# A change to a kernel

A Trainium2 kernel in raw Bass. Each change is traced through the code before it is run; then its result is given, and at the end why.

## The inputs

From the reference program:

~~~python
D_MODEL = 2048
BATCH = 1
SEQ = 256
DEPTH = 1
MIX_WIDTH = D_MODEL
FOURIER_WIDTH = MIX_WIDTH // 2
N_FOURIER_GROUPS = 4
FOURIER_GROUP_DIM = FOURIER_WIDTH // N_FOURIER_GROUPS
ATTN_WIDTH = MIX_WIDTH - FOURIER_WIDTH
HEAD_DIM = 128
N_HEADS = ATTN_WIDTH // HEAD_DIM
WINDOW_DILATIONS = ((128, 1), (512, 4), (2048, 16))
D_FF = 4 * D_MODEL
IN_WIDTH = FOURIER_WIDTH + 3 * ATTN_WIDTH
RMS_EPS = 1e-6
CTX_LEN = 256
GRID_W = 64
N_DIR = 2
MIX_WIDTH_2 = D_MODEL
GLA_HEADS = 4
GLA_WIDTH = MIX_WIDTH_2 // 2
GLA_DV = GLA_WIDTH // GLA_HEADS
GLA_DK = GLA_DV // 2
GLA_LR = 16
GLA_NORMALIZER = 16.0
MLSTM_HEADS = 4
MLSTM_WIDTH = MIX_WIDTH_2 - GLA_WIDTH
MLSTM_DV = MLSTM_WIDTH // MLSTM_HEADS
MLSTM_DK = MLSTM_DV // 2
CHUNK = 64
D_FF_2 = 128 * ((8 * D_MODEL // 3 + 127) // 128)
CONV_K = 3
EPS = 1e-6
PROJ_WIDTH = sum(PROJ_SIZES)
PROJ_SPLITS = tuple(int(s) for s in np.cumsum(PROJ_SIZES)[:-1])
_drawn_inputs = setup_inputs
def setup_inputs(seed=0):
    out = dict(first_inputs(seed))
    for name, value in second_inputs(seed + 1).items():
        if name != "x":
            out[name + "_2"] = value
    return out
def setup_inputs(seed=0):
    import zlib
    import numpy as np
    out = dict(_drawn_inputs(seed))
    spreads = {}
    factors = {'norm_mix_g': 3.703,
     'b_mod_2': 2.698,
     'gla_g_norm_2': 3.257,
     'mlstm_g_norm_2': 4.619,
     'conv_b_2': 23.508,
     'norm_mlp_g': 3.173,
     'g_norm2_2': 3.252}
    for name, (base, spread) in spreads.items():
        noise = np.random.default_rng([zlib.crc32(name.encode()), seed]).standard_normal(out[name].shape)
        drawn = base * np.exp(spread * noise) if base else spread * noise
        out[name] = __import__('jax').numpy.asarray(drawn.astype(out[name].dtype))
    for name, factor in factors.items():
        out[name] = (out[name] * factor).astype(out[name].dtype)
    return out
~~~

## The kernel

This version passes the check below. Parts that the changes do not touch are left out, as marked.

~~~python
import numpy as np
import concourse.bass as bass
from concourse import mybir
from contextlib import ExitStack
F32 = mybir.dt.float32
F32R = mybir.dt.float32r
U8 = mybir.dt.uint8
ALU = mybir.AluOpType
ACT = mybir.ActivationFunctionType
AX = mybir.AxisListType
P = 128
TOK = 256
TC = TOK // P
D = 2048
KD = D // P
# ... lines 16 to 32 left out
NBLK = 512
# ... lines 34 to 142 left out
class Chain:
    def __init__(self, eng, sem, base=0):
        self.eng, self.sem, self.base, self.k = eng, sem, base, 0
    def link(self, ins):
        self.k += 1
        ins.then_inc(self.sem, 1)
        self.eng.wait_ge(self.sem, self.base + self.k)
def turns(eng, p, body, after_first=None, at_cut=None):
    body(0, 0)
    if after_first is not None:
        after_first()
    cuts = p.cuts()
    for part in range(len(cuts) - 1):
        if part and at_cut is not None:
# ... lines 157 to 160 left out
def program(nc, t_in, gates_out, out):
# ... lines 162 to 164 left out
    with ctx:
        cur = [16512]
        def at(name, shape, dt, offset=None):
            size = int(np.prod(shape[1:])) * (1 if dt == U8 else 4)
            if offset is None:
# ... lines 170 to 178 left out
        u0 = cur[0]
        u2 = at("u2", [P, KD, 2, TOK], F32R)
        uhi, ulo = u2[:, :, 0, :], u2[:, :, 1, :]
# ... lines 182 to 193 left out
        K = 1024
        colA = at("colA", [P, 6, KD], F32, 229344 - 640)
        astat = at("astat", [P, NH, 8], F32, 229344 - 256)
        diag0 = at("diag0", [P, TC, P], F32, Z - 1024)
        def z_at(name, shape, dt, off, in_u=False):
            size = int(np.prod(shape[1:])) * 4
            if in_u:
                assert off + size <= 32 * K
                return at(name, shape, dt, u0 + off)
            assert Z + off + size <= 229344 - 640, (name, Z + off + size - 229344)
            return at(name, shape, dt, Z + off)
# ... lines 205 to 208 left out
        lev_in = z_at("lev_in", [P, 2 * LEVELS * P], F32, 60 * K)
        re = z_at("re", [P, 2, TOK], F32, 68 * K)
        qk = z_at("qk", [P, 2, 512], F32, 70 * K)
        bias = z_at("bias", [P, 512], F32, 74 * K)
        lg = z_at("lg", [P, 2, TC, TOK], F32, 76 * K)
        pT = z_at("pT", [P, 2, 2, TOK], F32, 80 * K)
        sqx = z_at("sqx", [P, TC, D], F32, 0)
        tpv = z_at("tpv", [P, 2, 512], F32, 24 * K)
        tpy = z_at("tpy", [P, 2, 512], F32, 48 * K)
        ahi = z_at("ahi", [P, 16, TOK], F32R, 0)
        alo = z_at("alo", [P, 16, TOK], F32R, 16 * K)
        rl = z_at("rl", [P, 1024], F32, 72 * K)
        sq = z_at("sq", [P, 1024], F32, 76 * K)
        c_all = z_at("c_all", [P, D], F32, 62 * K)
        cc_all = z_at("cc_all", [P, D], F32, 52 * K)
        c_all2 = z_at("c_all2", [P, D], F32, 74 * K)
# ... lines 225 to 237 left out
        LA = z_at("LA", [P, 2064], F32, 48 * K)
# ... lines 239 to 264 left out
        XX = z_at("XX", [P, 2, H, TOK], F32, 16 * K, True)
# ... lines 266 to 275 left out
        WW = at("WW", [P, 2, TC, TOK], F32, whi0 + 24 * K)
# ... lines 277 to 285 left out
        PSA = ctx.enter_context(nc.psum_tensor("PSA", [P, 8, 512], F32))
# ... lines 287 to 296 left out
        u_ready = sem("u_ready")
# ... lines 298 to 302 left out
        sumsq, varr, stdd, diag_done, tp_ready, tp_val, tp_hi = (sem(n) for n in (
            "sumsq", "varr", "stdd", "diag_done", "tp_ready", "tp_val", "tp_hi"))
# ... lines 305 to 337 left out
        WITH_SHIFT = [2, 3, 5]
# ... lines 339 to 369 left out
        def tp_banks(j):
            if j == 4:
                return (6, 7, 6, 7, 4, 5, 6, 7)
            return ((4, 5, 6, 7) if j == 2 else (2, 3, 5, 7)) * 2
        block = ctx.enter_context(nc.Block())
        @block.sync
        def _(sp):
# ... lines 377 to 447 left out
            def extra(p):
# ... lines 449 to 463 left out
                if p.name == "inC":
                    sp.wait_ge(sq_part, 16)
                    load(blr[:, :, :], t_in["b_lr"].partition_broadcast(P), "bl")
                    sp.wait_ge(tp_ready, 24)
# ... lines 468 to 488 left out
        @block.tensor
        def _(pe):
# ... lines 491 to 516 left out
            def narrow(x, part):
                if part == 0:
# ... lines 519 to 521 left out
                    pe.wait_ge(u_ready, 24 + 8 * x)
                    for k in range(KD):
                        mm = product(PSA[0:32, 4, 0:TOK], wsh[:, k, :], wsl[:, k, :], uhi[:, k, :], ulo[:, k, :], k == 0, k == KD - 1)
                    mm.then_inc(B["nar_ready"], 1)
                elif part == 1:
# ... lines 527 to 539 left out
            def stream(p, u0=None, a0=None, between={}):
                def body(i, part):
                    first = isinstance(i, int) and i == 0
                    for b in range(p.blocks):
                        nblk = p.blk0 + b + i * p.blocks
                        b0 = p.bank(b)
                        new = first and b == 0
                        for t in range(p.per_block):
                            if t == 0 and not (isinstance(nblk, int) and nblk < 2):
                                pe.wait_ge(acc_free, nblk - 1)
                            if new and u0 is not None:
                                if p.kind == "tok":
                                    pe.wait_ge(u_ready, u0 + t + 1)
                                elif t < 2:
                                    pe.wait_ge(u_ready, u0 + 4 * t + 4)
                            if new and a0 is not None:
                                per = 4 if p.name.startswith("dn1") else 2
                                pe.wait_ge(a_ready, a0 + (min(2 * t + 2, p.k) + per - 1) // per)
                            wh, wl = weights(p, i, b, t)
                            if p.kind == "tok":
                                xh, xl = (ahi, alo) if p.name.startswith("dn") else (uhi, ulo)
                                for kk in range(2):
                                    k = 2 * t + kk
                                    if k >= p.k:
                                        continue
                                    for tt in range(TC):
                                        c = slice(kk * 512, kk * 512 + 512)
                                        s_ = slice(tt * P, (tt + 1) * P)
                                        mm = product(PSA[:, b0 + tt, :], xh[:, k, s_], xl[:, k, s_], wh[:, c], wl[:, c], k == 0, k == p.k - 1)
                            else:
                                f, half = t // 2, t % 2
                                both, main = PSA[:, b0 + f, :], PSA[:, b0 + f, 0:TOK]
                                chunks = [(8 * half + kk, slice(kk * P, (kk + 1) * P)) for kk in range(8)]
                                if half:
                                    for k, c in chunks:
                                        pe.matmul(main, wl[:, c], uhi[:, k, :], start=False, stop=False)
                                for k, c in chunks:
                                    mm = pe.matmul(both, wh[:, c], u_pair[:, k, :], start=k == 0, stop=k == KD - 1)
                                if not half:
                                    for k, c in chunks:
                                        mm = pe.matmul(main, wl[:, c], uhi[:, k, :], start=False, stop=False)
                            mm.then_inc(tile_used, 1)
                            if first and (b, t) in between:
                                between[b, t]()
                turns(pe, p, body)
            def transposes(j, ns):
                banks = tp_banks(j)
                for n in ns:
                    if n == 0 and j != 4:
                        pe.wait_ge(diag_done, 2 * [0, 1, 2, 3, None, 4][j] + 2)
                    elif j == 4 and n % 2 == 0:
                        pe.wait_ge(B["y_done"], n // 2 + 1)
                    if n == 0 and j == 4:
                        pe.wait_ge(mini_done, BY["out2"].unit0)
                    if j == 4 and n in (2, 3):
                        pe.wait_ge(u_ready, 8 * j + n - 1)
                    if n >= 4:
                        pe.wait_ge(u_ready, 8 * j + n - 3)
                    for kk in range(2):
                        for t in range(TC):
                            k = 2 * n + kk
                            if j == 4:
                                src = zl[:, t, 2 + k // 4, (k % 4) * P:(k % 4 + 1) * P]
                            elif j == 2:
                                src = xc[:, t, k * P:(k + 1) * P]
                            else:
                                src = h[:, t, k * P:(k + 1) * P]
                            dst = PSA[:, banks[n], kk * TOK + t * P:kk * TOK + (t + 1) * P]
# ... lines 608 to 611 left out
                    mm.then_inc(tp_ready, 1)
# ... lines 613 to 617 left out
            stream(BY["in1"], u0=0, between=rest_of_transposes(BY["in1"], 0))
# ... lines 619 to 912 left out
        def _(act):
# ... lines 914 to 923 left out
            def evacuate(p, i, b):
# ... lines 925 to 933 left out
                if p.name in SUMMED:
                    act.wait_ge(h_part, PARTED.index(p.name) * 4 + nb + 1)
# ... lines 936 to 938 left out
                if p.kind == "feat":
# ... lines 940 to 946 left out
                    AF(low, PSA[:, b0:b0 + p.main // 2, TOK:2 * TOK], ACT.Copy).then_inc(low_copied, 1)
                if p.evac == "up1":
# ... lines 949 to 954 left out
                    AF(ahi[:, :, :].rearrange("p (n f) t -> p n (f t)", f=4)[:, nb, :], sq[:, :], ACT.Copy).then_inc(a_hi, 1)
# ... lines 956 to 960 left out
            def gated_high(p, i, b):
# ... lines 962 to 968 left out
                AF(dst, sv[:, 0:w, :], ACT.Copy).then_inc(a_hi, 1)
# ... lines 970 to 974 left out
            def split(p, i, b, t):
# ... lines 976 to 980 left out
                AF(whi[:, n % SLOTS, 0:w], raw[:, n % SLOTS, 0:w], ACT.Copy).then_inc(hi_done, 1)
            def mod_rows(bank, g, used):
# ... lines 983 to 985 left out
                AF(modrow[:, :], PSA[:, bank, 0:UW], ACT.Copy).then_inc(row_done, 1)
            def low_rank(x):
                act.wait_ge(B["nar_ready"], x + 1)
                AF(glrT[:, :], PSA[0:32, 4, 0:TOK], ACT.Copy).then_inc(B["glr_done"], 1)
# ... lines 990 to 1044 left out
            def deviation(s):
                if s in SUMMED.values():
                    act.wait_ge(varr, list(SUMMED.values()).index(s) + 1)
# ... lines 1048 to 1050 left out
            def sum_squares(s, src):
                for t in range(TC):
                    if src is h:
                        act.wait_ge(ld[f"x{t}"], 16)
                    elif t:
                        act.wait_ge(sumsq, s + t)
                    AF(junk[:, :] if src is xc else sqx[:, t, :], src[:, t, :], ACT.Square, accum_out=stat[:, s, t:t + 1]).then_inc(sumsq, 1)
                deviation(s)
            def transposes_hi(j, A, Bc, ns=range(8)):
                banks = tp_banks(j)
                for n in ns:
                    act.wait_ge(tp_ready, 8 * j + n + 1)
                    if A is None:
                        ins = AF(uhi[:, 2 * n:2 * n + 2, :], PSA[:, banks[n], :], ACT.Copy)
                    else:
                        for kk in range(2):
                            k = 2 * n + kk
                            ins = AF(uhi[:, k, :], PSA[:, banks[n], kk * TOK:(kk + 1) * TOK], ACT.Identity,
                                     scale=A[:, k:k + 1], bias=Bc[:, k:k + 1] if Bc is not None else 0.0)
                    ins.then_inc(tp_hi, 1)
            def shift(n, who):
                return modT[:, n * KD:(n + 1) * KD, who]
# ... lines 1073 to 1079 left out
            def mix1():
                for s in range(NH + 3):
                    if s < NG:
# ... lines 1083 to 1085 left out
                        AF(AB[:, s % 2, 0, :], PSA[:, 0, :], ACT.Copy).then_inc(fa_act, 1)
                    g = s - 1
                    if 0 <= g < NG:
# ... lines 1089 to 1091 left out
                        AF(re[:, :, :], PSA[:, 2, :], ACT.Copy).then_inc(fb_done, 1)
                    g = s - 2
                    if 0 <= g < NG:
                        act.wait_ge(fc_ready, g + 1)
                        AF(uhi[:, 2 * g:2 * g + 2, :], PSA[:, 3, :], ACT.Copy).then_inc(fc_hi, 1)
                    if s < NH:
# ... lines 1098 to 1100 left out
                        AF(qk[:, s % 2, :], PSA[:, 4, :], ACT.Copy).then_inc(qk_done, 1)
# ... lines 1102 to 1108 left out
                    if 0 <= hd < NH:
# ... lines 1110 to 1112 left out
                        AF(pT[:, hd % 2, :, :], PSA[:, 6, :], ACT.Copy).then_inc(pt_done, 1)
                    hd = s - 3
                    if 0 <= hd < NH:
                        act.wait_ge(o_ready, hd + 1)
                        AF(uhi[:, 8 + hd, :], PSA[:, 7, 0:TOK], ACT.Copy).then_inc(o_hi, 1)
                    if 6 <= s < 10:
                        split(BY["out1"], 0, 0, s - 6)
            def norm_mlp():
                deviation(1)
                transposes_hi(1, v_("g_mlp"), None)
            def norm_2():
                deviation(5)
                transposes_hi(5, colA[:, 5, :], shift(3, 0))
            def narrow_split():
                act.wait_ge(ld["ws"], 16)
                AF(wsh[:, :, :], wsr[:, :, :], ACT.Copy).then_inc(B["ws_split"], 1)
            def states_rows(u):
                mod_rows(STATE_BANKS[u], BY["states"].unit0 + u, BY["states"].seq0 + UNIT * (u + 1))
            def context_states():
                act.wait_ge(B["suf_ready"], 1)
                for n in range(4):
# ... lines 1134 to 1138 left out
                for n in range(4):
                    act.wait_ge(B["st_ready"], n + 1)
                    AF(S0[:, n // 2, 2 * (n % 2):2 * (n % 2) + 2, :], PSA[:, n, :], ACT.Copy).then_inc(B["st_done"], 1)
                states_rows(3)
                states_rows(4)
                for n in range(8):
                    act.wait_ge(B["cn_ready"], n + 1)
                    AF(CN[:, n // 4, n % 4, :], PSA[:, 4 + n % 2, 0:DV + 2], ACT.Copy).then_inc(B["cn_done"], 1)
                states_rows(5)
            def heads2():
# ... lines 1149 to 1168 left out
                AF(bT[:, 0, :, :], PSA[:, 6:8, :], ACT.Copy).then_inc(B["cum_done"], 1)
                act.wait_ge(B["gqt_ready"], 1)
                AF(gqT[:, :, :], PSA[:, 0:2, :], ACT.Copy, scale=DK ** -0.5).then_inc(B["gqt_act"], 1)
                decays(0)
                act.wait_ge(B["cum_ready"], 2)
                AF(bT[:, 1, :, :], PSA[:, 4:6, :], ACT.Copy).then_inc(B["cum_done"], 1)
                for m in range(2 * LEVELS - 1):
# ... lines 1176 to 1183 left out
                    if m == 4:
                        act.wait_ge(B["mt_ready"], 1)
                        AF(mqT[:, :, :], PSA[:, 0:2, :], ACT.Copy).then_inc(B["mt_act"], 1)
# ... lines 1187 to 1192 left out
                for n in range(4):
                    act.wait_ge(B["go_ready"], n + 1)
                    AF(zl[:, n // 2, 6 * (n % 2), :], PSA[:, (2 if n // 2 else 6) + n % 2, :], ACT.Copy).then_inc(B["go_done"], 1)
# ... lines 1196 to 1231 left out
            for n in range(4):
                ctx_norm[1, 4 + n] = lambda n=n: transposes_hi(2, colA[:, 2, :], shift(0, 1), (2 * n, 2 * n + 1))
# ... lines 1234 to 1243 left out
            for p in STREAMS:
                rest, over = over, {}
                if before is not None and before.evac == "up2":
                    for d, piece in parts(before).items():
# ... lines 1248 to 1250 left out
                        elif d > 1:
# ... lines 1252 to 1263 left out
                elif p.name == "up1_0":
                    first = {p.lead - 1: lambda: (flush(), norm_mlp())}
                elif p.name == "inC":
                    first = {p.lead - 1: flush, p.lead: lambda: deviation(3)}
                elif p.name == "out1":
                    first = {-1: lambda: (flush(), silu_rows(), root_table(1))}
                elif p.name == "inL":
                    first = {t: lambda ns=ns: transposes_hi(3, colA[:, 3, :], shift(0, 0), ns) for t, ns in HOOKS.items()}
                    first[-1] = flush
                elif p.name == "out2":
                    first = {-1: flush}
                elif p.name == "dn2_2":
                    first = {p.lead - 1: lambda: (flush(), root_table(2))}
                else:
                    first = {p.lead - 1: flush}
                stream(p, first, between.get(p.name, {}), early={"out1": 4, "out2": 6}.get(p.name, 0), rest=rest)
                before = p
            at_once(before)
            deviation(6)
# ... lines 1283 to 1288 stand in the diff
            def mod_adds(bank, g):
                dve.wait_ge(mini_ready, g + 1)
                g += UNIT_COL // 2
                bm = v_("b_mod").rearrange("p (n c) -> p n c", c=2)[:, g, :]
                TT(modT[:, :, :].rearrange("p (n c) w -> p n c w", c=2)[:, g, :, :],
                   PSA[:, bank, UW:UW + 4].rearrange("p (c w) -> p c w", w=2), bm.unsqueeze(2).broadcast_to([P, 2, 2]),
                   ALU.add).then_inc(mini_done, 1)
            TT, TS, STT, CP = dve.tensor_tensor, dve.tensor_scalar, dve.scalar_tensor_tensor, dve.tensor_copy
            def evacuate(p, i, b):
# ... lines 1298 to 1301 left out
                if p.evac == "res":
                    dve.wait_ge(tile_used, end)
                    hb = h[:, :, :].rearrange("p t (n c) -> p t n c", c=512)[:, :, nb, :]
                    if p.name in PARTED:
                        TT(hb[:, 0, :], PSA[:, b0, :], hb[:, 0, :], ALU.add).then_inc(h_part, 1)
                        TT(hb[:, 1, :], PSA[:, b0 + 1, :], hb[:, 1, :], ALU.add).then_inc(acc_free, 1)
                    else:
                        TT(hb, PSA[:, b0:b0 + 2, :], hb, ALU.add).then_inc(acc_free, 1)
                if p.evac == "gres":
# ... lines 1311 to 1315 left out
                    for t in range(TC):
                        ins = TT(gtmp[:, t, :], PSA[:, b0 + t, :], gb, ALU.mult)
                    ch.link(ins)
                    if p.name in PARTED:
                        TT(hb[:, 0, :], gtmp[:, 0, :], hb[:, 0, :], ALU.add).then_inc(h_part, 1)
                        TT(hb[:, 1, :], gtmp[:, 1, :], hb[:, 1, :], ALU.add).then_inc(acc_free, 1)
                    else:
                        TT(hb, gtmp[:, :, :], hb, ALU.add).then_inc(acc_free, 1)
                    if p.name == "dn2_2":
                        dve.wait_ge(acc_free, p.blk0 + nb + 1)
                        dve.wait_ge(h_part, PARTED.index(p.name) * 4 + nb + 1)
                        if nb == 0:
                            dve.wait_ge(ld["gf"], 32)
                        cols = slice(nb * NBLK, (nb + 1) * NBLK)
                        TT(hg[:, :, cols], h[:, :, cols], gfin[:, cols].unsqueeze(1).broadcast_to([P, TC, NBLK]), ALU.mult).then_inc(evac_step, 1)
                if p.evac == "up1":
                    dve.wait_ge(tile_used, end)
                    dve.wait_ge(low_copied, F0[p.name] + nb + 1)
                    TT(rl[:, :].rearrange("p (f t) -> p f t", f=4), PSA[:, b0:b0 + 4, 0:TOK], sq[:, :].rearrange("p (f t) -> p f t", f=4), ALU.add).then_inc(acc_free, 1)
                if p.evac == "up2":
# ... lines 1336 to 1338 left out
                    TT(gv[:, 0:2 * w, :], PSA[:, b0:b0 + 2 * w, 0:TOK], vlow[:, 0:2 * w, :], ALU.add).then_inc(acc_free, 1)
                    dve.wait_ge(acc_free, p.blk0 + nb + 1)
                    taps(p, i, b, (4, 0, 1))
            def taps(p, i, b, which):
# ... lines 1343 to 1350 left out
                for tap in which:
                    if tap != 4:
                        dve.wait_ge(evac_step, E0[p.name] + steps(p) * nb + order.index(tap))
                    dr, dc = tap // 3 - 1, tap % 3 - 1
                    ro = slice(max(0, -dr), 4 - max(0, dr))
                    ri = slice(max(0, dr), 4 + min(0, dr))
                    co = slice(max(0, -dc), 64 - max(0, dc))
                    ci = slice(max(0, dc), 64 + min(0, dc))
                    for n in range(w):
                        if tap == 4:
                            last = TS(cvv[n], gate[n], cwv[:, ck + n, 4:5], cbv[:, ck + n, :], ALU.mult, ALU.add)
                        else:
                            last = STT(cvv[n][:, ro, co], gate[n][:, ri, ci], cwv[:, ck + n, tap:tap + 1], cvv[n][:, ro, co], ALU.mult, ALU.add)
                    last.then_inc(evac_step if tap < 8 else cv_done, 1)
            def gate_times_value(p, i, b):
# ... lines 1366 to 1368 left out
                TT(sv[:, 0:w, :], gv[:, :, :].rearrange("p (n w) t -> p n w t", w=2)[:, 0:w, 1, :], sl[:, 0:w, :], ALU.mult).then_inc(sv_done, 1)
            def gated_low(p, i, b):
# ... lines 1371 to 1379 left out
                TT(dl, sv[:, 0:w, :], dh, ALU.subtract).then_inc(a_ready, 1)
# ... lines 1381 to 1390 left out
            def evacuate_low(p, i, b):
# ... lines 1392 to 1394 left out
                TT(alo[:, :, :].rearrange(f4, f=4)[:, nb, :], sq[:, :], ahi[:, :, :].rearrange(f4, f=4)[:, nb, :],
                   ALU.subtract).then_inc(a_ready, 1)
            def split(p, i, b, t):
# ... lines 1398 to 1402 left out
                TT(wlo[:, n % SLOTS, 0:w], raw[:, n % SLOTS, 0:w], whi[:, n % SLOTS, 0:w], ALU.subtract).then_inc(lo_done, 1)
            def mod_sum(p, i, b, j, who, vectors):
# ... lines 1405 to 1416 left out
                ins = STT(slot[:, :] if last else mod_junk[:, :], slot[:, :], 1.0, by[:, :], ALU.mult, ALU.mult, accum_out=modT[:, col, who:who + 1])
                ins.then_inc(mod_used if last else mod_half, 1)
# ... lines 1419 to 1432 left out
            def gates_mid(x):
                dve.wait_ge(ld["bl"], 16)
                dve.wait_ge(B["dec_ready"], x + 1)
                for t in range(TC):
                    ins = TT(LA[:, t * 1024:(t + 1) * 1024], PSA[:, 4 + 2 * t:6 + 2 * t, :], blr[:, :, :], ALU.add)
                ins.then_inc(B["dec_done"], 1)
            def gates_end(x):
                dve.wait_ge(B["abs_done"], x + 1)
                STT(LA[:, :], LA[:, :], 0.0, TM[:, :], ALU.min, ALU.subtract).then_inc(B["gate_done"], 1)
                dve.wait_ge(B["gate_done"], x + 1)
                for z in range(2):
                    ins = CP(gm[:, :, z, 1, 4 * z:4 * z + 4], LAf[:, :, z, :])
                ins.then_inc(B["gm_done"], 1)
            def stream(p, first, between={}, early=0, rest={}):
                def body(i, part):
                    for b in range(p.blocks):
                        for t in range(p.per_block):
# ... lines 1450 to 1455 left out
                            if t - (p.lead - 1) in parts(p):
# ... lines 1457 to 1459 left out
                                elif isinstance(i, int) and i == 0:
# ... lines 1461 to 1472 left out
                            if p.with_mods(i, part):
                                for j, (_, vectors, ops) in enumerate(p.mods):
                                    if t in ops:
                                        mod_sum(p, i, b, j, ops.index(t), vectors)
# ... lines 1477 to 1480 left out
            def summed(s):
                c = list(SUMMED.values()).index(s)
                dve.wait_ge(sq_part, 8 * (c + 1))
                dve.tensor_reduce(stat[:, s, 0:2], part[:, :, :], axis=AX.X, op=ALU.add).then_inc(varr, 1)
# ... lines 1485 to 1487 left out
            def diagonals(s, where):
                for t in range(TC):
                    TS(where[:, t, :], ident, stat[:, s, 2 + t:3 + t], None, ALU.mult).then_inc(diag_done, 1)
            def transposes_lo(j, A, Bc, ns=range(8)):
                buf = tpy if j == 2 else tpv
                banks = tp_banks(j)
                v0 = 8 * WITH_SHIFT.index(j) if Bc is not None else 0
                def shifted(n):
                    dve.wait_ge(tp_val, v0 + n + 1)
                    for kk in range(2):
                        k = 2 * n + kk
                        ins = TS(ulo[:, k, :], buf[:, n % 2, kk * TOK:(kk + 1) * TOK], Bc[:, k:k + 1], None, ALU.add)
                    ins.then_inc(u_ready, 1)
                for n in ns:
                    dve.wait_ge(tp_hi, 8 * j + n + 1)
                    if Bc is not None and n >= 2:
                        dve.wait_ge(u_ready, 8 * j + n - 1)
                    if A is None:
                        TT(ulo[:, 2 * n:2 * n + 2, :], PSA[:, banks[n], :], uhi[:, 2 * n:2 * n + 2, :], ALU.subtract).then_inc(u_ready, 1)
                        continue
                    for kk in range(2):
                        k = 2 * n + kk
                        cols = slice(kk * TOK, (kk + 1) * TOK)
                        dst = ulo[:, k, :] if Bc is None else buf[:, n % 2, cols]
                        ins = STT(dst, PSA[:, banks[n], cols], A[:, k:k + 1], uhi[:, k, :], ALU.mult, ALU.subtract)
                    if Bc is None:
                        ins.then_inc(u_ready, 1)
                        continue
                    ins.then_inc(tp_val, 1)
                    if n > ns[0]:
# ... lines 1518 to 1523 stand in the diff
                return colA[:, n, :]
            def shift(n, who):
                return modT[:, n * KD:(n + 1) * KD, who]
            def start():
                dve.memset(cst[:, 2 * KD:63], 0.0)
# ... lines 1529 to 1532 left out
            def mix1():
                dve.wait_ge(ld["cb"], 32)
                for s in range(NH + 3):
                    if s == 0:
                        ch.link(STT(bias[:, :], cB("dist"), -(2.0 ** (-8.0 / NH)), cB("logcount"), ALU.mult, ALU.add))
# ... lines 1538 to 1543 left out
                    if 0 <= g < NG:
                        dve.wait_ge(fc_hi, g + 1)
                        TT(ulo[:, 2 * g:2 * g + 2, :], PSA[:, 3, :], uhi[:, 2 * g:2 * g + 2, :], ALU.subtract).then_inc(fc_lo, 1)
                    hd = s - 1
                    if 0 <= hd < NH:
# ... lines 1549 to 1551 left out
                        L = lg[:, hd % 2, :, :]
                        ch.link(STT(L, PSA[:, 5, :], DH ** -0.5, bias[:, :], ALU.mult, ALU.add))
                        dve.tensor_reduce(astat[:, hd, 0:2], L, axis=AX.X, op=ALU.max, negate=True).then_inc(neg_max, 1)
                        if hd + 1 < NH:
                            ch.link(STT(bias[:, :], cB("dist"), -(2.0 ** (-8.0 * (hd + 2) / NH)), cB("logcount"), ALU.mult, ALU.add))
                        dve.wait_ge(exp_done, 2 * hd + 2)
                        ch.link(dve.reciprocal(astat[:, hd, 4:6], astat[:, hd, 2:4]))
                        for t in range(TC):
                            ins = TS(lg[:, hd % 2, t, :], lg[:, hd % 2, t, :], astat[:, hd, 4 + t:5 + t], None, ALU.mult)
                        ins.then_inc(prob_done, 1)
                    hd = s - 3
                    if 0 <= hd < NH:
                        dve.wait_ge(o_hi, hd + 1)
                        TT(ulo[:, 8 + hd, :], PSA[:, 7, 0:TOK], uhi[:, 8 + hd, :], ALU.subtract).then_inc(o_lo, 1)
                    if 6 <= s < 10:
                        split(BY["out1"], 0, 0, s - 6)
            def final(s, after, ts=range(TC)):
                dve.wait_ge(ld["gf"], 16)
                for t in ts:
                    STT(h[:, t, :], h[:, t, :], stat[:, s, 2 + t:3 + t], gfin1[:, :], ALU.mult, ALU.mult).then_inc(after, 1)
            def narrow_split():
                dve.wait_ge(B["ws_split"], 1)
                TT(wsl[:, :, :], wsr[:, :, :], wsh[:, :, :], ALU.subtract).then_inc(B["ws_low"], 1)
# ... lines 1575 to 1579 left out
            def gate_rows_sum(x, rows, bank):
# ... lines 1581 to 1583 left out
                ch.link(dve.tensor_tensor_scan(rows[:, 2, :], rows[:, 1, :], rows[:, 3, :], 0.0, ALU.add, ALU.add))
            def context_states():
                for n in range(4):
                    z, t = n // 2, n % 2
                    dve.wait_ge(B["suf_exp"], n + 1)
                    TT(KE[:, n, :], KE[:, n, :], zc[:, t, 0, :], ALU.mult).then_inc(B["ke_done"], 1)
# ... lines 1590 to 1593 left out
                ch.link(TS(rows[:, 4, :], rows[:, 2, :], -1.0, end, ALU.mult, ALU.add))
                ch.link(TT(rows[:, 4, :], rows[:, 4, :], rows[:, 0, :], ALU.add))
                ch.link(dve.tensor_reduce(mctx[:, 0:1], rows[:, 4, :], axis=AX.X, op=ALU.max))
                ch.link(TT(mctx[:, 0:1], mctx[:, 0:1], end, ALU.max))
                TS(mctx[:, 1:2], mctx[:, 0:1], -1.0, None, ALU.mult).then_inc(B["w_arg"], 1)
# ... lines 1599 to 1601 left out
                ch.link(TS(wcol[:, :, :, :], PSA[:, 7, 0:32].rearrange("p (z t e) -> p z t e", z=2, t=TC), DK ** -0.5, None, ALU.mult))
                for n in range(4):
                    z, t = n // 2, n % 2
                    TT(WK[:, n, :].rearrange("p (e k) -> p e k", e=H), zc[:, t, 1, :].rearrange("p (e k) -> p e k", e=H),
                       wcol[:, z, t, 4 * z:4 * z + 4].unsqueeze(2).broadcast_to([P, H, DK]), ALU.mult).then_inc(B["wk_done"], 1)
                for u in (2, 3, 4):
                    mod_adds(STATE_BANKS[u], BY["states"].unit0 + u)
            def heads2():
                heads = BY["heads"]
                STf = ST[:, :, :, :].rearrange("p e t j -> p (e t) j")
                def from_mid(m):
# ... lines 1613 to 1623 left out
                    TT(out_, b_, at_mid.broadcast_to(list(out_.shape)), ALU.subtract).then_inc(B["e_sub"], 1)
                def weigh(m):
# ... lines 1626 to 1629 left out
                    for second in range(2):
                        src = gqT if second != z else gkT
                        ins = TT(half_blocks(XX[:, m % 2, :, :], L, m % 2)[second], half_blocks(src[:, :, :], L, m % 2)[second],
                                 half_blocks(EEs[m % 2], L, m % 2)[second], ALU.mult)
                    ins.then_inc(B["qe_done"], 1)
# ... lines 1635 to 1646 left out
                def from_start(z):
# ... lines 1648 to 1650 left out
                    TT(qB[:, z, :, :], gqT[:, :, :], qB[:, z, :, :], ALU.mult).then_inc(B["qb_done"], 1)
                def keys_to_end(z):
                    dve.wait_ge(B["kt_exp"], z + 1)
                    k_ = kte1 if z else kte
                    TT(k_[:, :], k_[:, :], zl[:, z, 6, :], ALU.mult).then_inc(B["kt_done"], 1)
                def first_state(z):
                    dve.wait_ge(B["s1_ready"], z + 1)
                    for hd in range(H):
                        ins = STT(S1[z][:, hd, :], S0[:, z, hd, :], ebend[:, z, hd:hd + 1],
                                  PSA[:, hd // 2, (hd % 2) * DV:(hd % 2 + 1) * DV], ALU.mult, ALU.add)
                    ins.then_inc(B["s1_done"], 1)
                def row_chain(part):
# ... lines 1663 to 1667 left out
                    elif part == 2:
                        TS(rows2[:, 9, :], rows2[:, 4, :], -1.0, None, ALU.mult)
                        TT(rows2[:, 8, :], rows2[:, 4, :], rows2[:, 2, :], ALU.add).then_inc(B["w_arg"], 1)
# ... lines 1671 to 1677 left out
                def mk_columns():
                    dve.wait_ge(B["mt_ready"], 2)
                    TS(mkT[:, :, :], PSA[:, 0:2, :], DK ** -0.5, None, ALU.mult).then_inc(B["mt_dve"], 1)
# ... lines 1681 to 1692 left out
                STT(STf, PSA[:, 0:2, :].rearrange("p b (c j) -> p (b c) j", j=P), 2.0, diag, ALU.mult, ALU.mult).then_inc(B["dg_done"], 1)
# ... lines 1694 to 1707 left out
                def output(r):
# ... lines 1709 to 1716 left out
                    for jc in range(TC):
                        b_ = PSA[:, 2 + jc, 0:DV]
                        dst = zl[:, jc, (1 if hd < 2 else 7), (hd % 2) * DV:(hd % 2 + 1) * DV]
                        if z == 0:
                            ins = TS(dst, b_, hden[:, r % 2, jc, 1:2], None, ALU.mult)
                        else:
                            ins = STT(dst, b_, hden[:, r % 2, jc, 1:2], dst, ALU.mult, ALU.add)
                    ins.then_inc(B["mo_done"], 1)
                def gate_times_gain(blk):
                    dve.wait_ge(acc_free, BY["out2"].blk0)
                    gain = gnb[:, (blk - 2) // 2, :].unsqueeze(1).broadcast_to([P, 2, DV])
                    for t in range(TC):
                        g_ = zl[:, t, blk, :].rearrange("p (e d) -> p e d", e=2)
                        ins = TT(g_, g_, gain, ALU.mult)
                    ins.then_inc(B["gate_gn"], 1)
                def scales(x):
                    dve.wait_ge(B["ss_done"], 8 * x + 8)
                    TS(rst[:, 0, :, 4 * x:4 * x + 4], rst[:, 0, :, 4 * x:4 * x + 4], 1.0 / DV, eps, ALU.mult, ALU.add).then_inc(B["rs_var"], 1)
# ... lines 1735 to 1737 left out
                def gated(blk):
                    dve.wait_ge(B["gate_gn"], blk - 1)
                    for t in range(TC):
                        for hh in range(2):
                            n = 2 * (blk - 2) + hh
                            c = slice(hh * DV, (hh + 1) * DV)
                            ins = STT(zl[:, t, blk, c], zl[:, t, (0, 6, 1, 7)[n // 2], c], rst[:, 2, t, n:n + 1], zl[:, t, blk, c], ALU.mult, ALU.mult)
                    ins.then_inc(B["y_done"], 1)
                for s in range(9):
                    if s < 8:
# ... lines 1748 to 1751 left out
                        for t in range(TC):
                            ins = STT(WW[:, s % 2, t, :], PSA[:, s % 2, 0:TOK], gcol[:, 0, z, t, s:s + 1], minmask[:, z, t, :], ALU.add, ALU.min)
                        ins.then_inc(B["w_dve"], 1)
                        if s == 0:
                            dve.wait_ge(B["mt_act"], 1)
                        TT(qI[:, s % 2, :], mqT[:, hd, :], PSA[:, s % 2, TOK:2 * TOK], ALU.mult).then_inc(B["qi_done"], 1)
                        dve.wait_ge(B["w_act"], s + 1)
                        dve.wait_ge(B["ms_ready"], s + 1)
                        TT(WW[:, s % 2, :, :], WW[:, s % 2, :, :], PSA[:, 4 + s % 2, :], ALU.mult).then_inc(B["sw_done"], 1)
# ... lines 1761 to 1793 left out
            def first_split(t):
                split(BY["out2"], 0, 0, t)
            def out2():
                dve.wait_ge(mini_done, BY["out2"].unit0)
                modulated(5, 4, 0, "g_n2")
# ... lines 1799 to 1805 stand in the diff
                add_biases(BY["inL"].mod0, FOR_BOTH, FOR_BOTH + FOR_MLP, 1)
                modulated(2, 1, 1, "g_n1")
                inverse_rms(2)
                diagonals(2, diag0)
            def latent_diagonals():
                modulated(3, 1, 0, "g_n1")
                inverse_rms(4)
                dve.wait_ge(tp_ready, 24)
# ... lines 1814 to 1817 left out
            for n in range(4):
                ctx_norm[1, 4 + n] = lambda n=n: transposes_lo(2, colA[:, 2, :], shift(0, 1), (2 * n, 2 * n + 1))
            start()
            before, over = None, {}
            for p in STREAMS:
                rest, over = over, {}
                if before is not None and before.evac in ("up1", "up2"):
                    for d, piece in parts(before).items():
# ... lines 1826 to 1828 left out
                        elif d > 1:
# ... lines 1830 to 1841 left out
                elif p.name == "up1_0":
                    first = {p.lead - 1: lambda: (flush(), norm_mlp())}
                elif p.name == "inC":
                    first = {p.lead - 1: flush, p.lead: lambda: (summed(3), inverse_rms(3)), p.lead + 1: lambda: final(3, h_final, (0,)),
                             p.lead + 2: lambda: final(3, h_final, (1,))}
                elif p.name == "out1":
                    first = {-1: flush}
                elif p.name == "inL":
                    first = {t: lambda ns=ns: transposes_lo(3, colA[:, 3, :], shift(0, 0), ns) for t, ns in HOOKS.items()}
                    first[-1] = flush
                    first[6] = lambda: mod_adds(4, BY["states"].unit0 + 5)
                elif p.name == "out2":
# ... lines 1854 to 1863 left out
            for t, c in LAST[1::2]:
                TS(h[:, t, c * 1024:(c + 1) * 1024], hg[:, t, c * 1024:(c + 1) * 1024], stat[:, 6, 2 + t:3 + t], None, ALU.mult).then_inc(B["fin_done"], 1)
def constants():
# ... lines 1867 to 1872 left out
    const_a = np.concatenate([a[n] for n, _ in CONST_A], axis=1).astype(np.float32)
# ... lines 1874 to 1881 left out
    const_b = np.concatenate([b[n] for n, _ in CONST_B], axis=1).astype(np.float32)
    i, j = s[:, None], s[None, :]
    lv = []
    for z in range(2):
        for n in range(LEVELS):
            L = 2 ** n
# ... lines 1888 to 1958 left out
~~~

## The check

Each version is built for the chip and then run in the instruction-level simulator with its race detector on. The run must end, and the outputs must be finite and agree with the reference within bounds. A version can fail by a data race, a semaphore race, a deadlock, NaN or inf, wrong values, a read of memory that it has not written, or a refusal by the build. The simulator fills memory that was never written with NaN and refuses most reads of bytes that still belong to an earlier tile.

## Change 1, to the kernel above

~~~diff
--- before.py
+++ after.py
@@ -1283,6 +1283,13 @@
             act.wait_ge(B["inv_done"], 1)
             for t, c in LAST[0::2]:
                 AF(h[:, t, c * 1024:(c + 1) * 1024], hg[:, t, c * 1024:(c + 1) * 1024], ACT.Copy, scale=stat[:, 6, 2 + t:3 + t]).then_inc(B["fin_act"], 1)
+        @block.gpsimd
+        def _(pool):
+            for n in range(8):
+                pool.wait_ge(tp_val, 8 * WITH_SHIFT.index(5) + n + 1)
+                pool.wait_ge(tp_hi, 8 * 5 + n + 1)
+                pool.tensor_tensor(ulo[:, 2 * n:2 * n + 2, :], tpv[:, n % 2, :].rearrange("p (k t) -> p k t", k=2), uhi[:, 2 * n:2 * n + 2, :],
+                                   ALU.subtract).then_inc(u_ready, 1)
         @block.vector
         def _(dve):
             ch = Chain(dve, dve_step)
@@ -1518,6 +1525,17 @@
                         shifted(n - 1)
                 if Bc is not None:
                     shifted(ns[-1])
+            def values(j, A, Bc):
+                v0 = 8 * WITH_SHIFT.index(j)
+                for n in range(8):
+                    dve.wait_ge(tp_ready, 8 * j + n + 1)
+                    if n >= 2:
+                        dve.wait_ge(u_ready, 8 * j + n - 1)
+                    for kk in range(2):
+                        k = 2 * n + kk
+                        cols = slice(kk * TOK, (kk + 1) * TOK)
+                        ins = TS(tpv[:, n % 2, cols], PSA[:, tp_banks(j)[n], cols], A[:, k:k + 1], Bc[:, k:k + 1], ALU.mult, ALU.add)
+                    ins.then_inc(tp_val, 1)
             def modulated(n, scale, who, g):
                 m = modT[:, scale * KD:(scale + 1) * KD, who]
                 ch.link(STT(colA[:, n, :], m, 1.0, v_(g), ALU.add, ALU.mult))
@@ -1799,7 +1817,7 @@
                 summed(5)
                 inverse_rms(5)
                 diagonals(5, diag0)
-                transposes_lo(5, colA[:, 5, :], shift(3, 0))
+                values(5, colA[:, 5, :], shift(3, 0))
             interlude = {"in1": mix1, "inC": context_states, "inL": heads2, "out2": out2}
             def context_diagonals():
                 add_biases(BY["inL"].mod0, 0, FOR_BOTH, 2)
~~~

### Trace

1. The diff, hunk by hunk.
   - A new `@block.gpsimd` runs eight trips. It waits on `tp_val` and `tp_hi`, reads `tpv[:, n % 2, :]` and `uhi[:, 2n:2n+2, :]`, writes `ulo[:, 2n:2n+2, :]` and increments `u_ready`.
   - A new DVE function `values` waits on `tp_ready` and, from n=2, on `u_ready`. It reads banks `tp_banks(j)[n]` and the columns of A and Bc, writes `tpv`, and increments `tp_val`.
   - In `out2`, `transposes_lo(5, ...)` becomes `values(5, ...)`. The DVE waits on `tp_hi`, its `tp_val` waits and its `u_ready` increments for j=5 go with it.

2. Legality of the new operands. The Pool operands are `ulo`, `tpv` and `uhi`, all SBUF, so the rule that GpSimd cannot touch PSUM is respected. `tpv[:, n % 2, :]` is [128,512] and becomes [128,2,256]. `ulo[:, 2n:2n+2, :]` is [128,2,256] with a row stride inside `u2`, as is `uhi`. Shapes agree. The DVE operation has one PSUM tensor input and two F32 pointer scalars. Nothing here is illegal.

3. Numbers. `WITH_SHIFT = [2, 3, 5]`, so the index of 5 is 2 and `v0` is 16. Pool waits `tp_val` >= 17 at n=0, 20 at n=3, and 24 at n=7. Uses j=2 and j=3 gave 8 each, so 16 stand before, and `values` adds one per trip. Pool waits `tp_hi` >= 41, 44, 48; ACT's `transposes_hi(5, ...)` supplies these. Counts agree.

4. Could the circular waits deadlock? DVE n=0 and n=1 need only `tp_ready` 41 and 42. DVE n=2 waits `u_ready` >= 41, given by Pool n=0, which needs `tp_val` 17 and `tp_hi` 41. PE n=4 waits `u_ready` >= 41, also met. DVE n=7 waits 46, given by Pool n=5. The last Pool trip leaves 48, and the following stream with `u0 + 4 * t + 4` needs at most 48. The chain has no cycle.

5. Is `tpv` overwritten while Pool reads it? Slot 0 is written at n=0 and again at n=2. The wait for 41 means Pool trip 0 completed. At n=7 slot 1 last belonged to n=5, and 46 means Pool trip 5 completed. The slot reuse is closed by `dve.wait_ge(u_ready, 8 * j + n - 1)`.

6. Who used the bytes of `tpv` before the first write at n=0? The old code had `tp_hi` >= 41 before that write; the new one has only `tp_ready` >= 41. ACT passes `deviation(5)` before its transposes, and DVE passes `inverse_rms(5)` before the diagonals that PE needs. The inner lines of both are left out, but no printed ACT use of Z+24K falls between them. Later, `alo` covers Z+16K to Z+32K and holds these bytes, but its writes follow `tile_used` of a stream that waited for `u_ready` 48. This covers Pool's reads too.

7. Semaphore ownership of `u_ready`. DVE increments it up to 40 for j up to 4 and Pool does so from 41. Could a Pool increment satisfy a wait meant for DVE? Pool cannot pass `tp_val` 17 before PE has made the first of the j=5 transposes, and those follow the out2 stream that waited on the j=4 values. DVE's own increments also precede the `tp_val` ones on its queue. The ranges do not mix.

8. Do the PSUM banks get refilled too early? `tp_banks(5)` is (2,3,5,7,2,3,5,7). PE n=4 rewrites bank 2 after `u_ready` 41. That increment follows both `tp_hi` 41 and `tp_val` 17, hence both reads of bank 2. Same for n=7: 44 follows both reads of bank 7. PE against readers is closed.

9. What about the two readers against each other? ACT has `act.wait_ge(tp_ready, 8 * j + n + 1)` and then two `AF(uhi[:, k, :], PSA[:, banks[n], ...], ACT.Identity, ...)`. DVE now has `dve.wait_ge(tp_ready, 8 * j + n + 1)` and reads `PSA[:, tp_banks(j)[n], cols]`. At n=0 both wake at `tp_ready` 41 and both read bank 2, all 128 partitions, the same columns. The old `dve.wait_ge(tp_hi, 8 * j + n + 1)` put DVE after ACT; it left with the replaced call. The new `tp_hi` wait sits on Pool, after the DVE read.

10. Does some other wait order them? At n=2 DVE waits `u_ready` 41, which implies `tp_hi` 41 only: ACT is past bank 2, not past bank 5. ACT's n=2 read of bank 5 and DVE's n=2 read of bank 5 both start from `tp_ready` 43. At n=7 DVE waits 46, so ACT is past n=5, while n=7 in bank 7 is open on both sides. ACT never waits for `tp_val`. In all eight trips the pair is unordered.

11. Does read against read matter? The Trainium skill's page on PSUM (Partial Sum Buffer) states that ScalarE and VectorE on one bank and quadrant at once raise `PSUM_COLLISION`, reads against reads included, and that colliding readers mostly get wrong data. Equal bytes give no exemption. The pair meets this condition with nothing but timing between it.

12. Values if no collision is counted. DVE stores PSUM*A+B in fp32 and Pool subtracts the rounded `uhi`, so `ulo` holds the residual to fp32 rounding. The old form subtracted first and added the shift after. The results agree closely, so wrong values are not the expected first failure.

13. Weighing. Counts, slot reuse, refills, operand legality and the split ownership of `u_ready` close. What stays open is ACT and DVE reading the same bank from the same `tp_ready` value in each trip, beginning with bank 2 at n=0. The forecast is a PSUM bank conflict reported as a race; the remaining doubt is whether the detector counts two reads.

Verdict before the run: it fails with a data race (chance of passing: 36 in 100).

### Result

The version failed with a data race.

~~~text
PsumBankConflict: PSUM bank conflict (core 0): Activation READ(PSA) and the earlier DVE READ(PSA) both use PSUM bank 2, partitions 0-31, and nothing orders them: the earlier instruction is DVE instruction #1168 and engine Activation is only synchronized with DVE instructions through #1166.
Prior Instruction I-18607 : DVE TensorScalarPtr out=[dt.float32@tpv_77_set+256:[[1024, 128], [1, 256]]] in=[dt.float32@PSA_set+1280:[[4096, 128], [1, 256]], dt.float32@colA_63_set+81:[[96, 128], [1, 1]], dt.float32@modT_56_set+98:[[192, 128], [2, 1]]] op0=AluOpType.mult reverse0=False op1=AluOpType.add reverse1=False apply_transpose=False is_tensor_scalar_addr=False is_scalar_tensor_tensor=False is_tensor_tensor_scan=False negate_second_output=False  update:S[tp_val]++1
Current Instruction I-15438 : ACT Activation wait:S[tp_ready]>=41 out=[dt.float32r@u2_52_set:[[8192, 128], [1, 256]]] in=[dt.float32@PSA_set+1024:[[4096, 128], [1, 256]], dt.float32@modT_56_set+96:[[192, 128], [2, 1]], dt.float32@colA_63_set+80:[[96, 128], [1, 1]], 0] func=ActivationFunctionType.Identity 
~~~

## Trying a fix

Step 9 found it: DVE #1168, reading `PSA_set+1280`, is the `kk=1` read of `values` at n=0, in bank 2; Activation's `PSA_set+1024` read waits only for `tp_ready` 41. The DVE needs `tp_hi` in each trip, since Pool's wait comes too late.

~~~diff
--- before.py
+++ after.py
@@ -1529,5 +1529,5 @@
                 v0 = 8 * WITH_SHIFT.index(j)
                 for n in range(8):
-                    dve.wait_ge(tp_ready, 8 * j + n + 1)
+                    dve.wait_ge(tp_hi, 8 * j + n + 1)
                     if n >= 2:
                         dve.wait_ge(u_ready, 8 * j + n - 1)
~~~

Each `tp_hi` increment follows both Activation reads of its bank, so all eight DVE trips come after them; `tp_hi` 41 to 48 also implies the matching `tp_ready`. Activation waits for no Pool result before its first four trips, and later trips need only earlier `u_ready` counts, so no cycle appears. Pool still does the subtraction. The remaining risk is a fault the early stop hid, such as later reuse of `tpv` in left-out code. Chance of passing: 88 in 100.

The patched version passed the check.

The run confirms that the `tp_hi` wait orders Activation and DVE in every trip; the patched version was not run on a chip. It cures the fault: the second reader now starts after the first is done with that bank, and Pool keeps the subtraction. Given up is the DVE's start straight from `tp_ready`. Pool's own `tp_hi` wait is now implied by `tp_val`. A `tp_val` wait for 17 + n before each ACT trip n of j=5 would order the pair the other way round; one wait for all eight counts ahead of `transposes_hi` would deadlock, since the DVE's n=2 trip waits for Pool's first, which waits for `tp_hi` 41. The one wait for all eight counts was not run.

## Why change 1 failed

The rule that decides the case comes from the Trainium skill's PSUM page: ScalarE and VectorE must not use one bank × quadrant at once, reads included. In the kernel that passed, `dve.wait_ge(tp_hi, 8 * j + n + 1)` in `transposes_lo` held the DVE back until ACT had finished that bank. A chip is at risk too: the page reports an error status and mostly wrong data for colliding reads when the two overlap. Whether they overlap here is not run.

The trace in hindsight. Steps 9 and 10 decided it, and they hold. The doubt in step 13, whether the detector counts two reads, is settled: the message pairs READ with READ. Step 6's concern over the first write of `tpv` falls away in the patched version, since `tp_hi` 41 again precedes it. The failing run stopped at the conflict and did not test steps 4, 5 and 12; the patched version passed with the Pool block, its counts and its arithmetic in place. What steps 6 and 7 say of `deviation(5)`, `inverse_rms(5)` and the out2 stream, and step 4 of the `u0` of the following stream, rests on left-out lines.

To carry over. When a change moves a PSUM read or the wait before it to another engine, list every engine that still reads or writes that bank in the same quadrant and find the wait that orders each pair of engines, two reads included.
